# A change to a kernel

A Trainium2 kernel in raw Bass. Each change is traced through the code before it is run; then its result is given, and at the end why.

## The inputs

From the reference program:

~~~python
D_MODEL = 1024
BATCH = 1
SEQ = 512
DEPTH = 1
SB_HEADS = 8
SB_HEAD_DIM = 64
SB_WIDTH = SB_HEADS * SB_HEAD_DIM
SB_BLOCK = 128
POOL_WINDOWS = (2, 4, 8, 16)
POOL_GROUPS = 4
POOL_GROUP_DIM = 64
POOL_WIDTH = POOL_GROUPS * POOL_GROUP_DIM
GM_GROUPS = 4
GM_GROUP_DIM = 64
GM_WIDTH = GM_GROUPS * GM_GROUP_DIM
GM_CHUNK = 128
N_BRANCH = 3
D_FF = 4 * D_MODEL
RMS_EPS = 1e-6
IN_SIZES = (SB_WIDTH, SB_WIDTH, SB_WIDTH, POOL_WIDTH, GM_WIDTH, GM_WIDTH, N_BRANCH * D_MODEL)
D_IN = sum(IN_SIZES)
IN_SPLITS = tuple(int(s) for s in np.cumsum(IN_SIZES)[:-1])
GRID_W = 64
CTX_LEN = 256
N_MOD = 6
DIFF_HEADS = 4
DIFF_DH = 64
DIFF_VD = 2 * DIFF_DH
ATTN_WIDTH = DIFF_HEADS * DIFF_VD
HY_WIDTH = D_MODEL - ATTN_WIDTH
HY_ORDER = 2
HY_DIRS = 2
HY_EMB_DIM = 33
HY_BANDS = (HY_EMB_DIM - 1) // 2
HY_FILTER_ORDER = 64
HY_DECAY_TARGET = 1e-2
HY_FAST_DECAY_PCT = 0.3
HY_SLOW_DECAY_PCT = 1.5
Q_COLS = DIFF_HEADS * 2 * DIFF_DH
K_COLS = Q_COLS
V_COLS = ATTN_WIDTH
D_FF_2 = 2816
def setup_inputs(seed=0):
    out = dict(first_inputs(seed))
    for name, value in second_inputs(seed + 1).items():
        if name != "x":
            out[name + "_2"] = value
    return out
def setup_inputs(seed=0):
    import zlib
    import numpy as np
    out = dict(_drawn_inputs(seed))
    spreads = {}
    factors = {'gm_gain': 4.725,
     'b_spatial': 3.06,
     'ctx_2': 5.292,
     'c_ctx_2': 3.176,
     'b_mod_2': 7.126,
     'norm_mix_2': 8.0,
     'norm_ffn_2': 8.0,
     'lam_q1_2': 64.0,
     'lam_k1_2': 8.0,
     'lam_q2_2': 23.056,
     'lam_k2_2': 8.0,
     'subln_2': 40.313,
     'hy_conv_b_2': 43.025,
     'hy_b1_2': 3.642,
     'hy_b2_2': 2.741,
     'hy_freq_2': 8.0,
     'hy_norm_2': 39.978,
     'ffn_conv_b_2': 44.365,
     'final_norm_2': 2.799}
    for name, (base, spread) in spreads.items():
        noise = np.random.default_rng([zlib.crc32(name.encode()), seed]).standard_normal(out[name].shape)
        drawn = base * np.exp(spread * noise) if base else spread * noise
        out[name] = __import__('jax').numpy.asarray(drawn.astype(out[name].dtype))
    for name, factor in factors.items():
        out[name] = (out[name] * factor).astype(out[name].dtype)
    return out
~~~

## The kernel

This version passes the check below. Parts that the changes do not touch are left out, as marked.

~~~python
import numpy as np
import concourse.bass as bass
from concourse import mybir
from concourse.alu_op_type import AluOpType as ALU
from contextlib import ExitStack
F32 = mybir.dt.float32
F32R = mybir.dt.float32r
ACT = mybir.ActivationFunctionType
P = 128
S = 512
D = 1024
CHUNK = 2048
# ... lines 13 to 18 stand in the diff
MAGIC = 12582912.0
GATES = (8, 20)
# ... lines 21 to 25 left out
    def pack(blocks, kind="w"):
# ... lines 27 to 63 left out
    for hf in range(2):
# ... lines 65 to 109 left out
PLAN = plan()
UNITS, AT, MODS = [], {}, []
# ... lines 112 to 122 left out
NU = len(UNITS)
LAST_UNIT = {j: u for u, (j, _, _) in enumerate(UNITS)}
PRE = [u for u, (j, _, _) in enumerate(UNITS) if PLAN[j][0] == "pre"]
RAW_AT = {}
for _u in range(NU):
    for _i, _m in enumerate(MODS):
        if _m[2] == _u:
            for _h in range(2):
                RAW_AT["mod", _i, _h] = len(RAW_AT)
# ... lines 132 to 140 stand in the diff
class Waits:
    def __init__(self, engine, signal):
        self.engine, self.find, self.past = engine, signal, {}
    def wait_ge(self, name, n):
        s, before = self.find(name)
        if n > 0 and self.past.get(s.name, 0) < before + n:
            self.past[s.name] = before + n
            self.engine.wait_ge(s, before + n)
# ... lines 149 to 160 left out
BEFORE_IT = {f"{n}_{kind}": (kind, sum(k for _, k in names[:i]))
             for kind, names in SHARED.items() for i, (n, _) in enumerate(names)}
CHAINS = {"p_turn": (("p_n1", 8), ("p_n2", 8), ("p_n3", 8), ("p_n5", 4), ("p_n4", 8)),
# ... lines 164 to 170 stand in the diff
          "p_wide": (("p_o", 8), ("p_fo", 16), ("p_o2", 8), ("p_dn", 17)),
          "p_subn": (("p_sn", 4),),
          "high": (("qk_hi", 8), ("mx_hi", 4), ("ot_hi", 4), ("ef_hi", 4), ("g_hi", 12), ("ff_hi", 32), ("qk2_hi", 8),
                   ("ys_hi", 16), ("ug_hi", 22)),
# ... lines 175 to 182 stand in the diff
          "v_x": (("x2", 4), ("x1", 4), ("fin", 4)),
          "v_add": (("o2_xv", 2), ("dn_xv", 3)),
# ... lines 185 to 195 stand in the diff
BEFORE_IT.update({n: (kind, sum(k for _, k in names[:i]))
                  for kind, names in CHAINS.items() for i, (n, _) in enumerate(names)})
def lows(u):
    if u in PRE:
        return f"d_pre{u % SLOTS}", 32 * sum(1 for v in PRE if v <= u and v % SLOTS == u % SLOTS)
    n = sum(1 for v in POOL_LOW if v <= u)
    return ("lo_pool", n) if u in POOL_LOW else ("lo_dve", highs(u) - n)
def highs(u):
    return u + 1 - sum(1 for v in PRE if v <= u)
def mod_steps():
    out, n = [], 0
    for _, m, _ in MODS:
# ... lines 208 to 212 left out
def program(nc, a):
    ctx = ExitStack()
    with ctx:
        base = (nc.sbuf_base + 63) // 64 * 64
        names, sems, BANK = {}, {}, {}
        def at(name, kb, shape, dt=F32):
            names[name] = names.get(name, 0) + 1
            return nc.alloc_sbuf_tensor_at(f"{name}_{names[name]}", shape, dt, offset=base + int(kb * 1024))
# ... lines 221 to 225 left out
        def sem(name):
            return signal(name)[0]
# ... lines 228 to 232 left out
        HTh, HTl = at("HTh", 16, [P, 8, S], F32R), at("HTl", 32, [P, 8, S], F32R)
        TAB = [[at("tab", k, [P, 2, UNIT], F32R) for k in ks] for ks in ((128, 136), (32, 96))]
        RAW = [at("raw", 48 + 4 * i, [P, UNIT]) for i in range(RAWS)]
        WH = [at("wh", 64 + 4 * i, [P, UNIT], F32R) for i in range(SLOTS)]
        WL = [at("wl", 80 + 4 * i, [P, UNIT], F32R) for i in range(SLOTS)]
        FFh, FFl = at("FFh", 96, [P, 16, S], F32R), at("FFl", 128, [P, 16, S], F32R)
# ... lines 239 to 256 left out
        YS = [(at("ysh", k, [P, 2, S], F32R), at("ysl", k + 4, [P, 2, S], F32R)) for k in (0, 8, 168)]
# ... lines 258 to 263 stand in the diff
        TMP = at("TMP", 176, [P, 8, S])
# ... lines 265 to 270 left out
        SMT = at("small", 206.125, [P, 160])
# ... lines 272 to 274 left out
        PS = ctx.enter_context(nc.psum_tensor("PS", [P, 8, S], F32))
# ... lines 276 to 279 left out
        MOD, MODC, SILU = SMT[:, 0:48], SMT[:, 48:64], SMT[:, 64:80]
        AX, AC, AFF = SMT[:, 80:88], SMT[:, 88:96], SMT[:, 96:104]
        LAM, SUBG, LR, SUBR = SMT[:, 104:105], SMT[:, 105:106], SMT[:, 106:110], SMT[:, 110:158]
# ... lines 283 to 286 left out
        def T(k, n=S):
            return TMP[:, k, 0:n]
        def pp(name, i=0, n=1):
            return PPT[:, PP[name][0] + i:PP[name][0] + i + n]
        def f32(x):
            return x.bitcast(F32)
# ... lines 293 to 307 left out
        DIFF = [(h, qb) for h in range(4) for qb in range(4)]
# ... lines 309 to 311 left out
        CONV = ((0, slice(1, 256), slice(0, 255)), (2, slice(0, 255), slice(1, 256)),
# ... lines 313 to 334 left out
        def LOW_DONE(key, k):
# ... lines 336 to 341 stand in the diff
            return slice(256 * hf, 256 * hf + 256)
# ... lines 343 to 348 left out
        def tensor_program(engine):
# ... lines 350 to 352 left out
            at_unit = [-1]
            fresh = [False]
            turns = [tuple(range(8))]
            def bank(key, s, n, among=None):
                among = among or turns[0]
                i = place.get(among, -1) + 1
                place[among] = i
                b = among[i % len(among)]
                if drained[b] is not None:
                    e.wait_ge(drained[b][0], drained[b][1])
                drained[b] = (s, n)
                BANK[key] = b
                return b
            def mm(out, l, r, start, stop):
                return nc.tensor.matmul(out, l, r, start=start, stop=stop, skip_group_check=True)
            def used(i):
                if fresh[0]:
                    fresh[0] = False
                    i.then_inc(sem("w_used"), 1)
            def mm3(out, l, r, start, stop):
                used(mm(out, l[0], r[0], start, False))
                mm(out, l[0], r[1], False, False)
# ... lines 375 to 399 stand in the diff
                for j, k in enumerate(ks):
                    m = mm3(PS[:, b, :], weights(name, k * P, c, occ), xs(k), k == 0, k == ks[-1] and j == len(ks) - 1)
# ... lines 402 to 522 left out
                                m.then_inc(sem("p_sc"), 1)
# ... lines 524 to 773 left out
                r.then_inc(sem("p_ds"), 1)
# ... lines 775 to 916 left out
                            m.then_inc(sem("p_o2"), 1)
# ... lines 918 to 931 left out
                        m.then_inc(sem("p_n4"), 1)
# ... lines 933 to 944 left out
            def up_low(m, q):
                c, out = HALF(0), PS[:, BANK["up", m, q], HALF(0)]
                for k in KT:
                    _, w = (weights if (m, q, k) == (0, 0, 0) else held)("ffn_w_up_2", k * P, 2816 * q + m * P)
# ... lines 949 to 959 left out
            for m, q in FIRST:
                c = HALF(1)
                for k in KT:
                    e.wait_ge(*LOW_HALF(k, 1))
                    i = mm3(PS[:, BANK["up", m, q], c], weights("ffn_w_up_2", k * P, 2816 * q + m * P),
                            (HTh[:, k, c], HTl[:, k, c]), k == 0, k == 7)
# ... lines 966 to 973 stand in the diff
                            i = mm3(PS[:, b, :], weights("ffn_w_up_2", k * P, 2816 * q + m * P), HT(k), k == 0, k == 7)
                        i.then_inc(sem("p_up"), 1)
# ... lines 976 to 983 left out
        def scalar_program(engine):
            e = Waits(engine, signal)
# ... lines 986 to 999 stand in the diff
            def root(out, sums, dim, s, count):
                e.wait_ge(s, count)
# ... lines 1002 to 1018 left out
            def first(k):
                if k < 4:
                    weights(unit("w_in", 0, 1536 + k * P) + SLOTS - 1)
                    e.wait_ge("p_proj", k + 1)
                    ps = PS[:, BANK["proj", k], :]
# ... lines 1024 to 1039 left out
                        **({"scale": 0.125} if j < 4 else {})).then_inc(sem("qk_hi"), 1)
# ... lines 1041 to 1047 left out
                    act(T((4, 5, 4)[k]), T(3), ACT.Sin).then_inc(sem("f_sin"), 1)
# ... lines 1049 to 1289 left out
                act(dh, T(2 + r % 3), ACT.Copy, **({"scale": 0.125} if r < 4 else {})).then_inc(sem("qk2_hi"), 1)
# ... lines 1291 to 1301 left out
                    engine.dma_start(a["xs"].rearrange("(t p) d -> p t d", p=P), X[:, :, :]).then_inc(sem("d_xs"), 16)
# ... lines 1303 to 1338 left out
                    accum_out=ND[n % 4][:, 2 + m:3 + m]).then_inc(sem("df_e"), 1)
# ... lines 1340 to 1398 left out
            for o in range(2):
                for f in range(4):
                    weights(unit("dft_f", 128, f * P, o) + SLOTS - 1)
                    if f == 0 and o == 0:
                        e.wait_ge("sub_v", 4)
                        act(SUBR[:, 16:32], SUBR[:, 16:32], ACT.Sqrt, scale=2.0 ** -8,
                            bias=1e-6 * 2.0 ** -8).then_inc(sem("sub_rt"), 1)
# ... lines 1406 to 1440 left out
            engine.dma_start(X[:, :, :], a["xs"].rearrange("(t p) d -> p t d", p=P)).then_inc(sem("d_xb"), 16)
# ... lines 1442 to 1446 left out
            for k in range(4):
                e.wait_ge("p_n5", k + 1)
                act(O3h[:, k, :], PS[:, BANK["n5", k], :], ACT.Copy, scale=pp("hy_norm_2", k)).then_inc(sem("n5_hi"), 1)
# ... lines 1450 to 1455 left out
            def shifted_half(hf):
# ... lines 1457 to 1469 stand in the diff
                    if k == 3 and hf == 0:
# ... lines 1471 to 1479 left out
            for i in range(4):
# ... lines 1481 to 1484 left out
                else:
# ... lines 1486 to 1509 stand in the diff
                            for c, s in ((0, 7), (1, 12)):
                                cols = slice(256 * c, 256 * c + 256)
# ... lines 1512 to 1517 left out
                            act(half(Y, 3, 0), half(Y, 3, 0), ACT.Copy, scale=NL[:, 23:24]).then_inc(sem("fin_a"), 1)
# ... lines 1519 to 1526 left out
        def vector_program(engine):
            e = Waits(engine, signal)
            tt, ts, stt = nc.vector.tensor_tensor, nc.vector.tensor_scalar, nc.vector.scalar_tensor_tensor
            low, summed = [0], [0]
            def modulation(i, h):
                _, m, _ = MODS[i]
                j, c = RAW_AT["mod", i, h], 2 * m + h
                r = RAW[j % RAWS][:, :]
                e.wait_ge(f"d_raw{j % RAWS}", 16 * (j // RAWS + 1))
                e.wait_ge("d_sc", 16)
                if m < 8:
# ... lines 1538 to 1540 left out
                    e.wait_ge("mod_acc", MOD_STEPS[i] - 4 + 2 * h)
                    stt(TMP[:, 6:8, :].rearrange("p a n -> p (a n)"), r, 1.0, BC[0][:, :], ALU.mult, ALU.mult,
# ... lines 1543 to 1558 stand in the diff
                    low[0] += 1
            for i in range(4):
# ... lines 1561 to 1563 left out
                ts(Y[:, i, :], X[:, i, :], N1[:, 12 + i:13 + i], None, ALU.mult).then_inc(sem("n1_xn"), 1)
            e.wait_ge("d_c", 16)
            for k in KT:
                e.wait_ge("n1_hi", k + 1)
                stt(HTl[:, k, :], PS[:, BANK["n1", k], :], pp("g_mix_pre", k), f32(HTh[:, k, :]), ALU.mult,
                    ALU.subtract).then_inc(sem("n1_lo"), 1)
# ... lines 1570 to 1585 left out
            def filter_layer(l):
                ps, y, n = PS[:, BANK["filt", l], :], T(3), T((4, 5, 4)[l])
# ... lines 1588 to 1651 left out
                stt(x, z, 0.0, x, ALU.max, ALU.add).then_inc(sem("sb_sp"), 1)
# ... lines 1653 to 1655 left out
                nc.vector.tensor_copy(SPH[h % 2][:, o], x).then_inc(sem("sb_ph"), 1)
# ... lines 1657 to 1947 left out
                    nc.vector.reduce_max(r[:, m:m + 1], s, axis=mybir.AxisListType.X, negate=True).then_inc(sem("df_mx"), 1)
# ... lines 1949 to 1952 left out
                nc.vector.reciprocal(q, r[:, 2:4]).then_inc(sem("df_r"), 1)
                e.wait_ge("df_r", 2 * n + 1)
                e.wait_ge("lam_v", 5)
                ts(r[:, 4:5], r[:, 2:3], q[:, 1:2], LAM, ALU.mult, ALU.mult).then_inc(sem("df_r"), 1)
# ... lines 1957 to 2056 left out
            def out_2(i, n):
                q = 4 * n + i
                x = half(X, i, n)
                e.wait_ge("p_o2", q + 1)
# ... lines 2061 to 2068 left out
            def shifted_half(hf):
                c = HALF(hf)
                def close(k):
# ... lines 2072 to 2085 stand in the diff
                    if k == 3 and hf == 0:
                        total(N4, 2, "n4_v", "o2_sq")
                for k in (6, 7):
                    close(k)
            def scaled_n4(i):
                factor(N4, i, "n4_v", "n4_rt")
                ts(XN4[:, i, :], X[:, i, :], N4[:, 20 + i:21 + i], None, ALU.mult).then_inc(sem("n4_xn"), 1)
# ... lines 2093 to 2112 left out
            def last_tile():
# ... lines 2114 to 2116 left out
                for c in range(2):
                    cols, wide = slice(256 * c, 256 * c + 256), slice(S + 256 * c, S + 256 * c + 256)
                    e.wait_ge("p_dn", 16 + c)
# ... lines 2120 to 2129 left out
                e.wait_ge("nl_rt", 4)
                nc.vector.reciprocal(NL[:, 23:24], NL[:, 19:20]).then_inc(sem("nl_v"), 1)
# ... lines 2132 to 2152 stand in the diff
                        x = half(X, i, n)
                        if c == 15:
                            last_tile()
                            continue
                        e.wait_ge("p_dn", c + 1)
# ... lines 2158 to 2170 left out
        def gpsimd_program(engine):
            e = Waits(engine, signal)
# ... lines 2173 to 2185 stand in the diff
            def load_pre(u):
                k, i = u % SLOTS, PRE.index(u)
                e.wait_ge("w_used", u - SLOTS + 1)
                engine.dma_start(WH[k][:, :], a["wd"][i, 0]).then_inc(sem(f"d_pre{k}"), 16)
                engine.dma_start(WL[k][:, :], a["wd"][i, 1]).then_inc(sem(f"d_pre{k}"), 16)
# ... lines 2191 to 2206 left out
            nc.gpsimd.memset(DEC[0:1, :].rearrange("p (o d c) -> p o d c", o=2, d=2)[:, :, 1, :], 0.0).then_inc(sem("dec0"), 1)
# ... lines 2208 to 2215 left out
                    tt(T(k), T(3), T(5), op).then_inc(sem("tap_ed"), 1)
# ... lines 2217 to 2220 left out
                tt(dst[pr, j, sh:], src[pr, j, sh:], src[pr, j, :S - sh], ALU.add).then_inc(sem("pg"), 1)
                e.wait_ge("pg", grown[0] + 1)
                nc.gpsimd.tensor_copy(dst[pr, j, 0:sh], src[pr, j, 0:sh]).then_inc(sem("pg"), 1)
# ... lines 2224 to 2235 left out
                tt(src[pr, j, 0:16], src[pr, j, 0:16], cnt[pr, j, :], ALU.mult).then_inc(sem("pg"), 1)
# ... lines 2237 to 2239 left out
                                    fill=0.0, base=0, channel_multiplier=-1).then_inc(sem("pg"), 1)
# ... lines 2241 to 2252 left out
                tt(z, z, GU[:, j, :], ALU.mult).then_inc(sem("mx_gu"), 1)
# ... lines 2254 to 2264 left out
                tt(BC[m][:, S:], EG[3 * m + 1], EG[3 * m + 2], ALU.add).then_inc(sem("eg_add"), 1)
# ... lines 2266 to 2268 left out
                tt(x[0], x[0], x[1], ALU.add).then_inc(sem("g_add"), 1)
                e.wait_ge("g_mul", 3 * q + 3)
                e.wait_ge("g_add", 2 * q + 1)
                tt(x[0], x[0], x[2], ALU.add).then_inc(sem("g_add"), 1)
# ... lines 2273 to 2335 left out
            for hf in range(2):
# ... lines 2337 to 2349 stand in the diff
                    e.wait_ge("n4_xn", 4)
# ... lines 2351 to 2353 left out
        def sync_program(engine):
            e = Waits(engine, signal)
            loaded = [0]
            def load():
                n = loaded[0]
                kind, x, h = LOADS[n]
                if n >= RAWS:
# ... lines 2361 to 2368 stand in the diff
                    order, odd, _ = PLAN[j][1][0][0]
                    for k in (0, 1, 6, 7):
                        e.wait_ge(f"d_tap{k}", 64)
                    engine.dma_start(RAW[r][:, :].rearrange("p (t c) -> p t c", t=2),
                                     a["taps"][order, odd, :, o // S:o // S + 2, :]).then_inc(sem(f"d_raw{r}"), 16)
                else:
                    engine.dma_start(RAW[r][:, :w], a["ws"][j, :, o:o + w]).then_inc(sem(f"d_raw{r}"), 16)
                loaded[0] += 1
            def weights(upto):
                while loaded[0] < len(LOADS):
                    kind, x, _ = LOADS[loaded[0] - RAWS]
                    if (x if kind == "unit" else MODS[x][2]) > upto:
                        return
                    load()
# ... lines 2383 to 2385 left out
            engine.dma_start(PPT[:, :], a["pp"]).then_inc(sem("d_c"), 16)
# ... lines 2387 to 2516 left out
    tl = np.linspace(0.0, 1.0, L, dtype=np.float32)
# ... lines 2518 to 2546 left out
    at = np.arange(256)
# ... lines 2548 to 2551 left out
def kernel(**inputs):
# ... lines 2553 to 2563 left out
    for j, (kind, blocks) in enumerate(chunks):
# ... lines 2565 to 2574 left out
        at = 0
# ... lines 2576 to 2607 left out
    args = {k: nc.dram_tensor("in_" + k, list(v.shape), F32, kind="ExternalInput").ap() for k, v in arrays.items()}
    args["out"] = nc.dram_tensor("out", [S, D], F32, kind="ExternalOutput").ap()
    args["kd"] = nc.dram_tensor("kd", [2, 4, P, 2, S], F32, kind="Internal").ap()
    args["taps"] = nc.dram_tensor("taps", [2, 2, P, 4, S], F32, kind="Internal").ap()
# ... lines 2612 to 2614 left out
    args["xs"] = nc.dram_tensor("xs", [S, D], F32, kind="Internal").ap()
# ... lines 2616 to 2619 left out
~~~

## The check

Each version is built for the chip and then run in the instruction-level simulator with its race detector on. The run must end, and the outputs must be finite and agree with the reference within bounds. A version can fail by a data race, a semaphore race, a deadlock, NaN or inf, wrong values, a read of memory that it has not written, or a refusal by the build. The simulator fills memory that was never written with NaN and refuses most reads of bytes that still belong to an earlier tile.

## Change 1, to the kernel above

~~~diff
--- before.py
+++ after.py
@@ -13,6 +13,9 @@
 UNIT = 1024
 SLOTS = 4
 RAWS = 4
+HALFSLOT = 512
+SEVEN = range(3, 22)
+LEAD = 5
 EARLY = 2
 AHEAD = 8
 BEFORE = 8
@@ -132,9 +135,64 @@
     if _u not in PRE:
         RAW_AT["unit", _u, 0] = len(RAW_AT)
 LOADS = list(RAW_AT)
-POOL_LOW = [u for u in range(NU) if u not in PRE and (
-    u < 2 or AT["w_in_2", 0, 1536][0][0] + SLOTS - 1 <= u < AT["w_out_2", 0, 0][0][0] + SLOTS - 1
-    or any(u == AT[x][0][0] for x in (((0, 1, 2), 0, 0), ((1, 1, 2), 0, 0), ("w_ff_in", 0, 0))))]
+RUNS = (range(3, 12), range(12, 22))
+PAIR = {m: tuple(AT["ffn_w_up_2", 0, o + m * P][0][0] for o in (0, 2816)) for m in SEVEN}
+PAIR_OF = {u: (m, x) for m, us in PAIR.items() for x, u in enumerate(us)}
+def uses():
+    out = []
+    for u in range(NU):
+        if u not in PAIR_OF:
+            out.append(("unit", u))
+            continue
+        m, x = PAIR_OF[u]
+        if x:
+            continue
+        run = RUNS[m in RUNS[1]]
+        out.append(("A11", m))
+        if m > run[0]:
+            out += [("S4", m - 1), ("A22", m - 1)]
+        out += [(n, m) for n in ("S2", "A12", "S1", "S3")]
+        if m == run[-1]:
+            out += [("S4", m), ("A22", m)]
+    return out
+USES = uses()
+NUSE = len(USES)
+USE = {x: j for j, x in enumerate(USES)}
+def places():
+    at, out, last, free = 0, [], {}, []
+    for j, (kind, _) in enumerate(USES):
+        n = 2 if kind == "unit" else 1
+        at += at % n
+        out.append((at // 2 % SLOTS, at % 2 * HALFSLOT))
+        free.append(max(last.get((at + i) % (2 * SLOTS), -1) for i in range(n)) + 1)
+        for i in range(n):
+            last[(at + i) % (2 * SLOTS)] = j
+        at += n
+    return out, free
+PLACE, FREE = places()
+def ahead(j):
+    i = j
+    while i + 1 < NUSE and i + 1 <= j + LEAD and FREE[i + 1] <= j:
+        i += 1
+    return i
+def ahead_of(u):
+    return ahead(USE["unit", u])
+def sums():
+    out = []
+    for run in RUNS:
+        out += [(n, run[0]) for n in ("S1", "S3", "S2")]
+        for m in run:
+            out.append(("S4", m))
+            if m + 1 in run:
+                out += [(n, m + 1) for n in ("S1", "S3", "S2")]
+    return out
+SUMS = sums()
+def summed_at(n, m):
+    return "w_sum", SUMS.index((n, m)) + 1
+POOL_LOW = [j for j in range(NUSE) if j not in PRE and (
+    j < 2 or AT["w_in_2", 0, 1536][0][0] + SLOTS - 1 <= j < AT["w_out_2", 0, 0][0][0] + SLOTS - 1
+    or any(j == AT[x][0][0] for x in (((0, 1, 2), 0, 0), ((1, 1, 2), 0, 0), ("w_ff_in", 0, 0)))
+    or USES[j][0] == "A22")]
 KT = range(8)
 def unit(name, r, c, occ=0):
     return AT[name, r, c][occ][0]
@@ -164,7 +222,7 @@
           "p_first": (("p_proj", 4), ("p_gmv", 4), ("p_qk", 8), ("p_v", 4)),
           "p_side": (("p_filt", 3), ("p_tap", 16), ("p_mix", 4)),
           "p_early": (("p_eg", 6), ("p_eb", 4), ("p_ef", 2)),
-          "p_score": (("p_sc", 24), ("p_ds", 16)),
+          "p_score": (("p_sc", 24), ("p_ds", 16), ("p_part", 76)),
           "p_weight": (("p_lk", 24), ("p_dt", 16)),
           "p_value": (("p_val", 24), ("p_dv", 16)),
           "p_narrow": (("p_ff", 32), ("p_up", 44)),
@@ -175,8 +233,8 @@
           "low": (("qk_lo", 8), ("mx_lo", 4), ("ot_lo", 4), ("g_lo", 12), ("qk2_lo", 8)),
           "v_side": (("f_red", 21), ("tap_mul", 16), ("pg_pool", 4), ("gm_nv", 4), ("mx_z", 2)),
           "v_gate": (("eg_raw", 6), ("eg_mul", 4), ("ef_v", 8), ("g_mul", 18)),
-          "v_score": (("sb_sp", 24), ("df_mx", 32)),
-          "v_split": (("sb_ph", 24), ("df_r", 32)),
+          "v_score": (("sb_sp", 24), ("df_mx", 32), ("part_v", 76)),
+          "v_split": (("sb_ph", 24), ("df_r", 32), ("t_lo", 4)),
           "v_weight": (("sb_pl", 24), ("df_w", 16)),
           "v_narrow": (("ff_sq", 32), ("uc_v", 154), ("fin_y", 3)),
           "v_wide": (("o_y", 8), ("fo_y", 16), ("o2_v", 8), ("dn_v", 17)),
@@ -185,11 +243,11 @@
           "v_sub": (("sub_v", 7), ("o2_lo", 4)),
           "a_first": (("proj_ev", 4), ("gmv_ev", 4), ("v_ev", 4), ("fo_c", 8)),
           "a_sig": (("eg_sig", 6), ("g_sig", 18)),
-          "a_filt": (("f_sin", 3), ("dec", 4)),
+          "a_filt": (("f_sin", 3), ("dec", 4), ("part_cp", 38)),
           "a_narrow": (("ff_relu", 32), ("up_a", 22), ("fin_a", 1)),
-          "a_exp": (("sb_e2", 24), ("df_e", 32)),
-          "g_side": (("dec0", 1), ("tap_ed", 16), ("pg", 17), ("mx_gu", 2)),
-          "g_sum": (("eg_add", 2), ("g_add", 12)),
+          "a_exp": (("sb_e2", 24), ("df_e", 32), ("t_hi", 4)),
+          "g_side": (("dec0", 1), ("tap_ed", 16), ("pg", 17), ("mx_gu", 2), ("t_sum", 4)),
+          "g_sum": (("eg_add", 2), ("g_add", 12), ("w_sum", 76)),
           "g_wide": (("o2_xp", 6), ("dn_xp", 14)),
           "p_qk2": (("p_q2", 4), ("p_kx", 4)),
           "low_pool": (("ff_lo", 32), ("ys_lo", 16), ("ug_lo", 22))}
@@ -258,6 +316,12 @@
         O3h, O3l = at("O3h", 152, [P, 4, S], F32R), at("O3l", 160, [P, 4, S], F32R)
         XN3, XN4 = at("xn3", 168, [P, 4, S]), at("xn4", 96, [P, 4, D])
         Y = at("Y", 160, [P, 4, D])
+        Z4 = at("z4", 112, [P, 8, S])
+        TF = [at("tf", 136 + 4 * i, [P, 4, 256]) for i in range(4)]
+        TH = [(at("th", k, [P, 4, 256], F32R), at("tl", k + 4, [P, 4, 256], F32R)) for k in (152, 160, 168, 120)]
+        S1W = at("s1w", 200, [P, HALFSLOT])
+        P1C = [at("p1c", 202 + i, [P, 256]) for i in range(2)]
+        P5C = at("p5c", 204, [P, 256])
         V1 = at("V1", 160, [P, 4, S])
         W4 = at("w4", 168, [P, D])
         NEG = at("neg", 202, [P, 2, P], F32R)
@@ -336,6 +400,32 @@
             return key + ("_lp" if k % 4 == 1 else "_lo"), NORM_LOW(k)
         def LOW_HALF(k, hf):
             return ("n4_lp", 2 * hf + k // 4 + 1) if k % 4 == 1 else ("n4_lo", 6 * hf + k + 1 - (k + 2) // 4)
+        def source(n, m):
+            a, b = (RAW[RAW_AT["unit", u, 0] % RAWS] for u in PAIR[m])
+            return {"A11": a[:, 0:HALFSLOT], "A12": a[:, HALFSLOT:], "A22": b[:, HALFSLOT:], "S1": S1W[:, :],
+                    "S2": a[:, 0:HALFSLOT], "S3": b[:, 0:HALFSLOT], "S4": a[:, HALFSLOT:]}[n]
+        def raw_ready(u):
+            i = RAW_AT["unit", u, 0]
+            return f"d_raw{i % RAWS}", 16 * (i // RAWS + 1)
+        def slot(j):
+            k, o = PLACE[j]
+            n = UNITS[USES[j][1]][2] if USES[j][0] == "unit" else HALFSLOT
+            return WH[k][:, o:o + n], WL[k][:, o:o + n]
+        def at_step(m, i):
+            n, back = (("A11", 0), ("S4", 1), ("A22", 1), ("S2", 0), ("A12", 0), ("S1", 0), ("S3", 0))[i]
+            if back and m - 1 not in RUNS[m in RUNS[1]]:
+                return USE["A11", m]
+            return USE[n, m - back]
+        def UP_AHEAD(m, o):
+            j = ahead_of(unit("ffn_w_up_2", 0, o + m * P))
+            return min(j, USE["A11", SEVEN[0]]) if m < 2 else j
+        def PART(m, i):
+            return "p_part", 4 * (m - SEVEN[0]) + i + 1
+        def COPIED(m, i):
+            return "part_cp", 2 * (m - SEVEN[0]) + i + 1
+        def ADDED(m, i):
+            return "part_v", 4 * (m - SEVEN[0]) + i + 1
+        LEFT_HALF, RIGHT_HALF = slice(0, 256), slice(256, 512)
         def Z_HALF(k, hf):
             return "n4_za" if k % 4 > 1 else "n4_zv", 4 * hf + 2 * (k // 4) + k % 2 + 1
         def HALF(hf):
@@ -375,25 +465,30 @@
                 return mm(out, l[1], r[0], False, stop)
             def tp(out, in_):
                 return nc.tensor.transpose(out, in_, IDENT)
+            def begin(j):
+                if j != at_unit[0]:
+                    assert j == at_unit[0] + 1
+                    at_unit[0] = j
+                    fresh[0] = j > 0
+                    s, n_low = lows(j)
+                    e.wait_ge(s, n_low)
             def weights(name, r, c, occ=0):
                 u, o, n = AT[name, r, c][occ]
-                if u != at_unit[0]:
-                    assert u == at_unit[0] + 1
-                    at_unit[0] = u
-                    fresh[0] = u > 0
-                    s, n_low = lows(u)
-                    e.wait_ge(s, n_low)
-                k = u % SLOTS
+                j = USE["unit", u]
+                begin(j)
+                k = PLACE[j][0]
                 return WH[k][:, o:o + n], WL[k][:, o:o + n]
             def held(name, r, c):
                 u, o, n = AT[name, r, c][0]
-                e.wait_ge(*lows(u))
-                k = u % SLOTS
+                j = USE["unit", u]
+                e.wait_ge(*lows(j))
+                k = PLACE[j][0]
                 return WH[k][:, o:o + n], WL[k][:, o:o + n]
             def high(name, r, c):
                 u, o, n = AT[name, r, c][0]
-                e.wait_ge("w_hi", highs(u))
-                return WH[u % SLOTS][:, o:o + n]
+                j = USE["unit", u]
+                e.wait_ge("w_hi", highs(j))
+                return WH[PLACE[j][0]][:, o:o + n]
             def tile(h, l, k):
                 return h[:, k, :], l[:, k, :]
             def group(b, name, c, xs, ks, occ=0):
@@ -966,8 +1061,49 @@
                 i.then_inc(sem("p_up"), 1)
             early_banks = tuple(BANK["up", m, q] for m, q in FIRST)
             turns[0] = tuple(x for x in range(8) if x not in early_banks) + early_banks
+            def product(n, m, out, xs, start):
+                begin(USE[n, m])
+                h, l = slot(USE[n, m])
+                for k in range(4):
+                    c = slice(k * P, (k + 1) * P)
+                    i = mm3(out, (h[:, c], l[:, c]), xs(k), start and k == 0, k == 3)
+                return i
+            def quarter(k0, c):
+                return lambda k: (HTh[:, k0 + k, c], HTl[:, k0 + k, c])
+            def turned(i):
+                def xs(k):
+                    e.wait_ge("t_lo", i + 1)
+                    return TH[i][0][:, k, :], TH[i][1][:, k, :]
+                return xs
+            def up_bank(m, q, c):
+                return PS[:, BANK["up", m, q], c]
+            def seven_first(m):
+                for q in range(2):
+                    bank(("up", m, q), "uc_v", 7 * m + 6 + q)
+                product("A11", m, up_bank(m, 0, LEFT_HALF), quarter(0, HALF(0)), True).then_inc(sem("p_part"), 1)
+            def seven_rest(m):
+                product("S2", m, up_bank(m, 1, RIGHT_HALF), turned(1), True).then_inc(sem("p_part"), 1)
+                e.wait_ge(*COPIED(m, 0))
+                product("A12", m, up_bank(m, 0, LEFT_HALF), quarter(4, HALF(0)), False)
+                product("S1", m, up_bank(m, 0, RIGHT_HALF), turned(0), True).then_inc(sem("p_part"), 1)
+                e.wait_ge(*ADDED(m, 0))
+                product("S3", m, up_bank(m, 1, LEFT_HALF), turned(2), True).then_inc(sem("p_part"), 1)
+            def seven_last(m):
+                e.wait_ge(*ADDED(m, 1))
+                product("S4", m, up_bank(m, 0, RIGHT_HALF), quarter(4, HALF(1)), False).then_inc(sem("p_up"), 1)
+                e.wait_ge(*ADDED(m, 3))
+                product("A22", m, up_bank(m, 1, LEFT_HALF), turned(3), False).then_inc(sem("p_up"), 1)
             for first_m, count in ((0, 12), (12, 10)):
+                run = RUNS[first_m > 0]
                 for m in range(first_m, first_m + count):
+                    if m in run:
+                        seven_first(m)
+                        if m > run[0]:
+                            seven_last(m - 1)
+                        seven_rest(m)
+                        if m == run[-1]:
+                            seven_last(m)
+                        continue
                     for q in range(2 if m > 1 else 0):
                         b = bank(("up", m, q), "uc_v", 7 * m + (6 if q == 0 else 7))
                         for k in KT:
@@ -986,14 +1122,21 @@
             act = nc.scalar.activation
             done = [0]
             def weights(upto):
-                while done[0] <= min(upto, NU - 1):
-                    u = done[0]
-                    if u not in PRE:
+                while done[0] <= min(upto, NUSE - 1):
+                    j = done[0]
+                    kind, u = USES[j]
+                    if kind != "unit":
+                        if kind[0] == "A":
+                            e.wait_ge(*raw_ready(PAIR[u][kind == "A22"]))
+                        else:
+                            e.wait_ge(*summed_at(kind, u))
+                        e.wait_ge("w_used", FREE[j])
+                        act(slot(j)[0], source(kind, u), ACT.Copy).then_inc(sem("w_hi"), 1)
+                    elif u not in PRE:
                         i, n = RAW_AT["unit", u, 0], UNITS[u][2]
-                        e.wait_ge(f"d_raw{i % RAWS}", 16 * (i // RAWS + 1))
-                        if u >= SLOTS:
-                            e.wait_ge("w_used", u - SLOTS + 1)
-                        act(WH[u % SLOTS][:, :n], RAW[i % RAWS][:, :n], ACT.Copy).then_inc(sem("w_hi"), 1)
+                        e.wait_ge(*raw_ready(u))
+                        e.wait_ge("w_used", FREE[j])
+                        act(slot(j)[0], RAW[i % RAWS][:, :n], ACT.Copy).then_inc(sem("w_hi"), 1)
                     done[0] += 1
             def tables(name):
                 nc.scalar.preload_act_table_set(name)
@@ -1457,13 +1600,11 @@
                 c = HALF(hf)
                 def close(k):
                     e.wait_ge(*Z_HALF(k, hf))
-                    act(HTh[:, k, c], T(4 + k % 4)[:, c], ACT.Copy).then_inc(sem("n4_hi"), 1)
+                    act(HTh[:, k, c], Z4[:, k, c], ACT.Copy).then_inc(sem("n4_hi"), 1)
                 for k in KT:
                     if k % 4 > 1:
                         e.wait_ge("p_n4", 4 * hf + k // 2 + 1)
-                        if k >= 4:
-                            e.wait_ge(*LOW_HALF(k - 4, hf))
-                        act(T(4 + k % 4)[:, c], PS[:, BANK["n4", hf, k // 2], HALF(k % 2)], ACT.Identity,
+                        act(Z4[:, k, c], PS[:, BANK["n4", hf, k // 2], HALF(k % 2)], ACT.Identity,
                             scale=AFF[:, k:k + 1], bias=MOD[:, 24 + k:25 + k]).then_inc(sem("n4_za"), 1)
                     if k > 1:
                         close(k - 2)
@@ -1486,24 +1627,70 @@
                     root(N4[:, 16 + i:17 + i], N4[:, 8 + i:9 + i], D, "n4_v", 2 * i + 1).then_inc(sem("n4_rt"), 1)
             weights(u + SLOTS + 3)
             shifted_half(1)
+            def centre(m):
+                e.wait_ge("p_up", 2 * m + 1)
+                e.wait_ge("ug_lo", m - 3)
+                act(T(m % 4), PS[:, BANK["up", m, 0], :], ACT.Identity, scale=pp("ffn_conv_w_2", 22 + m),
+                    bias=pp("ffn_conv_b_2", m)).then_inc(sem("up_a"), 1)
+            def gelu(m):
+                e.wait_ge("uc_v", 7 * m + 6)
+                act(T(m % 4), T(m % 4), ACT.Gelu).then_inc(sem("up_g"), 1)
+            def gated_high(m, first_m):
+                e.wait_ge("uc_v", 7 * m + 7)
+                if first_m:
+                    e.wait_ge("p_dn", 8)
+                act(FFh[:, m - first_m, :], T(m % 4), ACT.Copy).then_inc(sem("ug_hi"), 1)
+            def turned_high(i):
+                e.wait_ge("t_sum", 4 if i == 3 else i + 1)
+                e.wait_ge("p_o2", 8)
+                if i == 3:
+                    e.wait_ge("n4_lo", 12)
+                    e.wait_ge("n4_lp", 4)
+                act(TH[i][0][:, :, :], TF[i][:, :, :], ACT.Copy).then_inc(sem("t_hi"), 1)
+            def kept(m, i):
+                e.wait_ge(*PART(m, 2 * i))
+                if i == 0:
+                    act(P1C[m % 2][:, :], PS[:, BANK["up", m, 0], LEFT_HALF], ACT.Copy).then_inc(sem("part_cp"), 1)
+                else:
+                    if m > SEVEN[0]:
+                        e.wait_ge(*ADDED(m - 1, 3))
+                    act(P5C[:, :], PS[:, BANK["up", m, 0], RIGHT_HALF], ACT.Copy).then_inc(sem("part_cp"), 1)
             for first_m, count in ((0, 12), (12, 10)):
-                for m in range(first_m, first_m + count):
-                    weights(unit("ffn_w_up_2", 0, 2816 + m * P) + SLOTS - 1)
-                    e.wait_ge("p_up", 2 * m + 1)
-                    e.wait_ge("ug_lo", m - 3)
-                    z = T(m % 4)
-                    act(z, PS[:, BANK["up", m, 0], :], ACT.Identity, scale=pp("ffn_conv_w_2", 22 + m),
-                        bias=pp("ffn_conv_b_2", m)).then_inc(sem("up_a"), 1)
-                    e.wait_ge("uc_v", 7 * m + 6)
-                    act(z, z, ACT.Gelu).then_inc(sem("up_g"), 1)
-                    e.wait_ge("uc_v", 7 * m + 7)
-                    if first_m:
-                        e.wait_ge("p_dn", 8)
-                    act(FFh[:, m - first_m, :], z, ACT.Copy).then_inc(sem("ug_hi"), 1)
+                run = RUNS[first_m > 0]
+                for m in range(first_m, run[0]):
+                    weights(UP_AHEAD(m, 2816))
+                    centre(m)
+                    gelu(m)
+                    gated_high(m, first_m)
+                    if m < 2:
+                        for i in (2 * m, 2 * m + 1):
+                            turned_high(i)
+                for m in run:
+                    back = m > run[0]
+                    weights(ahead(at_step(m, 0)))
+                    kept(m, 0)
+                    weights(ahead(at_step(m, 1)))
+                    if back:
+                        centre(m - 1)
+                    weights(ahead(at_step(m, 3)))
+                    if back:
+                        gelu(m - 1)
+                    weights(ahead(at_step(m, 4)))
+                    kept(m, 1)
+                    weights(ahead(at_step(m, 5)))
+                    if back:
+                        gated_high(m - 1, first_m)
+                    weights(ahead(at_step(m, 6)))
+                m = run[-1]
+                weights(ahead(USE["S4", m]))
+                centre(m)
+                weights(ahead(USE["A22", m]))
+                gelu(m)
+                gated_high(m, first_m)
                 if first_m:
                     tables("sqrt_and_others")
                 for n in range(2):
-                    weights(unit("ffn_w_down_2", (first_m + count - 1) * P, n * S) + SLOTS - 1)
+                    weights(ahead_of(unit("ffn_w_down_2", (first_m + count - 1) * P, n * S)))
                     for i in range(4 if first_m else 0):
                         q = 4 * n + i
                         if q == 7:
@@ -1543,16 +1730,20 @@
                         accum_out=MODC[:, c:c + 1]).then_inc(sem("mod_acc"), 1)
                 stt(r, r, 1.0, SC[:, :], ALU.mult, ALU.mult, accum_out=MOD[:, c:c + 1]).then_inc(sem("mod_acc"), 1)
             def weights(upto):
-                while low[0] <= min(upto, NU - 1):
+                while low[0] <= min(upto, NUSE - 1):
                     u = low[0]
                     begun = summed[0] < len(MODS) and MODS[summed[0]][2] == u
                     if begun:
                         modulation(summed[0], 0)
                     if u not in POOL_LOW and u not in PRE:
-                        n, k = UNITS[u][2], u % SLOTS
+                        h, l = slot(u)
+                        kind, x = USES[u]
                         e.wait_ge("w_hi", highs(u))
-                        tt(WL[k][:, :n], RAW[RAW_AT["unit", u, 0] % RAWS][:, :n], f32(WH[k][:, :n]),
-                           ALU.subtract).then_inc(sem("lo_dve"), 1)
+                        if kind == "unit":
+                            tt(l, RAW[RAW_AT["unit", x, 0] % RAWS][:, :UNITS[x][2]], f32(h),
+                               ALU.subtract).then_inc(sem("lo_dve"), 1)
+                        else:
+                            tt(l, source(kind, x), f32(h), ALU.subtract).then_inc(sem("lo_dve"), 1)
                     if begun:
                         modulation(summed[0], 1)
                         summed[0] += 1
@@ -2072,14 +2263,12 @@
                     if k % 4 == 1:
                         return
                     e.wait_ge("n4_hi", 8 * hf + k + 1)
-                    tt(HTl[:, k, c], T(4 + k % 4)[:, c], f32(HTh[:, k, c]), ALU.subtract).then_inc(sem("n4_lo"), 1)
+                    tt(HTl[:, k, c], Z4[:, k, c], f32(HTh[:, k, c]), ALU.subtract).then_inc(sem("n4_lo"), 1)
                 for k in KT:
                     if k % 4 < 2:
                         e.wait_ge("p_n4", 4 * hf + k // 2 + 1)
                         e.wait_ge("ax", 3)
-                        if k >= 4:
-                            e.wait_ge(*LOW_HALF(k - 4, hf))
-                        ts(T(4 + k % 4)[:, c], PS[:, BANK["n4", hf, k // 2], HALF(k % 2)], AFF[:, k:k + 1],
+                        ts(Z4[:, k, c], PS[:, BANK["n4", hf, k // 2], HALF(k % 2)], AFF[:, k:k + 1],
                            MOD[:, 24 + k:25 + k], ALU.mult, ALU.add).then_inc(sem("n4_zv"), 1)
                     if k > 1:
                         close(k - 2)
@@ -2132,21 +2321,69 @@
                 e.wait_ge("nl_v", 9)
                 e.wait_ge("fin_y", 3)
                 ts(y[:, S:], y[:, S:], NL[:, 23:24], None, ALU.mult).then_inc(sem("fin"), 1)
+            def up_conv(m):
+                z, ps = T(m % 4), PS[:, BANK["up", m, 0], :]
+                e.wait_ge("up_a", m + 1)
+                for i, (w, do, di) in enumerate(CONV):
+                    e.wait_ge("uc_v", 7 * m + i)
+                    stt(z[:, do], ps[:, di], pp("ffn_conv_w_2", 22 * w + m), z[:, do], ALU.mult,
+                        ALU.add).then_inc(sem("uc_v"), 1)
+            def up_gate(m):
+                e.wait_ge("up_g", m + 1)
+                e.wait_ge("p_up", 2 * m + 2)
+                tt(T(m % 4), T(m % 4), PS[:, BANK["up", m, 1], :], ALU.mult).then_inc(sem("uc_v"), 1)
+            def turned_low(i):
+                e.wait_ge("t_hi", i + 1)
+                tt(TH[i][1][:, :, :], TF[i][:, :, :], f32(TH[i][0][:, :, :]), ALU.subtract).then_inc(sem("t_lo"), 1)
+            def first_sum(m):
+                v = P1C[m % 2][:, :]
+                e.wait_ge(*COPIED(m, 0))
+                e.wait_ge(*PART(m, 1))
+                tt(v, PS[:, BANK["up", m, 1], RIGHT_HALF], v, ALU.add).then_inc(sem("part_v"), 1)
+            def second_sum(m):
+                x, v = PS[:, BANK["up", m, 0], RIGHT_HALF], P1C[m % 2][:, :]
+                e.wait_ge(*COPIED(m, 1))
+                e.wait_ge(*ADDED(m, 0))
+                tt(x, x, v, ALU.add).then_inc(sem("part_v"), 1)
+            def last_sums(m):
+                x, y = PS[:, BANK["up", m, 1], LEFT_HALF], PS[:, BANK["up", m, 1], RIGHT_HALF]
+                e.wait_ge(*PART(m, 3))
+                tt(x, x, P1C[m % 2][:, :], ALU.add).then_inc(sem("part_v"), 1)
+                e.wait_ge(*ADDED(m, 2))
+                tt(y, x, P5C[:, :], ALU.add).then_inc(sem("part_v"), 1)
             for first_m, count in ((0, 12), (12, 10)):
-                for m in range(first_m, first_m + count):
-                    z, ps = T(m % 4), PS[:, BANK["up", m, 0], :]
-                    weights(unit("ffn_w_up_2", 0, m * P) + SLOTS - 1)
-                    e.wait_ge("up_a", m + 1)
-                    for i, (w, do, di) in enumerate(CONV):
-                        e.wait_ge("uc_v", 7 * m + i)
-                        stt(z[:, do], ps[:, di], pp("ffn_conv_w_2", 22 * w + m), z[:, do], ALU.mult,
-                            ALU.add).then_inc(sem("uc_v"), 1)
-                    weights(unit("ffn_w_up_2", 0, 2816 + m * P) + SLOTS - 1)
-                    e.wait_ge("up_g", m + 1)
-                    e.wait_ge("p_up", 2 * m + 2)
-                    tt(z, z, PS[:, BANK["up", m, 1], :], ALU.mult).then_inc(sem("uc_v"), 1)
+                run = RUNS[first_m > 0]
+                for m in range(first_m, run[0]):
+                    weights(UP_AHEAD(m, 0))
+                    up_conv(m)
+                    weights(UP_AHEAD(m, 2816))
+                    up_gate(m)
+                    if m in (1, 2):
+                        for i in (2 * m - 2, 2 * m - 1):
+                            turned_low(i)
+                for m in run:
+                    back = m > run[0]
+                    if back:
+                        last_sums(m - 1)
+                    weights(ahead(at_step(m, 0)))
+                    weights(ahead(at_step(m, 1)))
+                    if back:
+                        up_conv(m - 1)
+                    weights(ahead(at_step(m, 3)))
+                    first_sum(m)
+                    weights(ahead(at_step(m, 4)))
+                    if back:
+                        up_gate(m - 1)
+                    weights(ahead(at_step(m, 5)))
+                    second_sum(m)
+                m = run[-1]
+                last_sums(m)
+                weights(ahead(USE["S4", m]))
+                up_conv(m)
+                weights(ahead(USE["A22", m]))
+                up_gate(m)
                 for n in range(2):
-                    weights(unit("ffn_w_down_2", (first_m + count - 1) * P, n * S) + SLOTS - 1)
+                    weights(ahead_of(unit("ffn_w_down_2", (first_m + count - 1) * P, n * S)))
                     for i in range(4):
                         q = 4 * n + i
                         c = (8 if first_m else 0) + q
@@ -2173,13 +2410,17 @@
             tt = nc.gpsimd.tensor_tensor
             low = [0]
             def weights(upto):
-                while low[0] <= min(upto, NU - 1):
+                while low[0] <= min(upto, NUSE - 1):
                     u = low[0]
                     if u in POOL_LOW:
-                        n, k = UNITS[u][2], u % SLOTS
+                        h, l = slot(u)
+                        kind, x = USES[u]
                         e.wait_ge("w_hi", highs(u))
-                        tt(WL[k][:, :n], RAW[RAW_AT["unit", u, 0] % RAWS][:, :n], f32(WH[k][:, :n]),
-                           ALU.subtract).then_inc(sem("lo_pool"), 1)
+                        if kind == "unit":
+                            tt(l, RAW[RAW_AT["unit", x, 0] % RAWS][:, :UNITS[x][2]], f32(h),
+                               ALU.subtract).then_inc(sem("lo_pool"), 1)
+                        else:
+                            tt(l, source(kind, x), f32(h), ALU.subtract).then_inc(sem("lo_pool"), 1)
                     if u in PRE:
                         load_pre(u)
                     low[0] += 1
@@ -2337,13 +2578,67 @@
                 for k in (1, 5):
                     c = HALF(hf)
                     e.wait_ge("n4_hi", 8 * hf + k + 1)
-                    tt(HTl[:, k, c], T(5)[:, c], f32(HTh[:, k, c]), ALU.subtract).then_inc(sem("n4_lp"), 1)
+                    tt(HTl[:, k, c], Z4[:, k, c], f32(HTh[:, k, c]), ALU.subtract).then_inc(sem("n4_lp"), 1)
                     weights(unit("ffn_w_up_2", 0, 0))
+            def gated_low(m, first_m):
+                e.wait_ge("ug_hi", m + 1)
+                if m == 4:
+                    e.wait_ge("t_lo", 4)
+                tt(FFl[:, m - first_m, :], T(m % 4), f32(FFh[:, m - first_m, :]), ALU.subtract).then_inc(sem("ug_lo"), 1)
+            def shared_sums():
+                b11, b12 = Z4[:, 0:4, HALF(0)], Z4[:, 0:4, HALF(1)]
+                b21, b22 = Z4[:, 4:8, HALF(0)], Z4[:, 4:8, HALF(1)]
+                t1, t2, t3, t4 = (x[:, :, :] for x in TF)
+                e.wait_ge("p_o2", 8)
+                e.wait_ge("n4_zv", 8)
+                e.wait_ge("n4_za", 8)
+                tt(t1, b12, b11, ALU.subtract).then_inc(sem("t_sum"), 1)
+                e.wait_ge("t_sum", 1)
+                tt(t2, b22, t1, ALU.subtract).then_inc(sem("t_sum"), 1)
+                tt(t3, b22, b12, ALU.subtract).then_inc(sem("t_sum"), 1)
+                e.wait_ge("t_sum", 2)
+                tt(t4, b21, t2, ALU.subtract).then_inc(sem("t_sum"), 1)
+            def weight_s1_s3(m):
+                s1, s3 = source("S1", m), source("S3", m)
+                e.wait_ge(*raw_ready(PAIR[m][1]))
+                if m > SEVEN[0]:
+                    e.wait_ge(*lows(USE["S1", m - 1]))
+                    e.wait_ge(*summed_at("S2", m - 1))
+                else:
+                    e.wait_ge("p_n4", 8)
+                tt(s1, s3, source("A22", m), ALU.add).then_inc(sem("w_sum"), 1)
+                e.wait_ge(*raw_ready(PAIR[m][0]))
+                e.wait_ge(*summed_at("S1", m))
+                tt(s3, source("A11", m), s3, ALU.subtract).then_inc(sem("w_sum"), 1)
+            def weight_s2(m):
+                e.wait_ge(*lows(USE["A11", m]))
+                e.wait_ge(*summed_at("S3", m))
+                tt(source("S2", m), source("S1", m), source("A11", m), ALU.subtract).then_inc(sem("w_sum"), 1)
+            def weight_s4(m):
+                e.wait_ge(*lows(USE["A12", m]))
+                e.wait_ge(*summed_at("S2", m))
+                tt(source("S4", m), source("A12", m), source("S2", m), ALU.subtract).then_inc(sem("w_sum"), 1)
             for first_m, count in ((0, 12), (12, 10)):
-                for m in range(first_m, first_m + count):
-                    e.wait_ge("ug_hi", m + 1)
-                    tt(FFl[:, m - first_m, :], T(m % 4), f32(FFh[:, m - first_m, :]), ALU.subtract).then_inc(sem("ug_lo"), 1)
+                run = RUNS[first_m > 0]
+                if first_m == 0:
+                    shared_sums()
+                    gated_low(0, 0)
+                    weight_s1_s3(run[0])
+                    weight_s2(run[0])
+                for m in run:
+                    weight_s4(m)
+                    if m - 2 >= first_m:
+                        gated_low(m - 2, first_m)
+                    if m + 1 in run:
+                        weight_s1_s3(m + 1)
+                        weight_s2(m + 1)
+                    weights(USE["A22", m])
+                for m in run[-2:]:
+                    gated_low(m, first_m)
                 for q in range(6 if first_m else 8):
+                    if first_m == 0 and q == 4:
+                        weight_s1_s3(RUNS[1][0])
+                        weight_s2(RUNS[1][0])
                     x = half(X, q % 4, q // 4)
                     c = (8 if first_m else 0) + q
                     e.wait_ge("dn_v", c + 1)
@@ -2361,8 +2656,12 @@
                     was, y, g = LOADS[n - RAWS]
                     if was == "mod":
                         e.wait_ge("mod_acc", MOD_STEPS[y] - (1 - g) * (2 if MODS[y][1] < 8 else 1))
+                    elif y in PAIR_OF:
+                        m, b = PAIR_OF[y]
+                        for op in (("S3", "A22") if b else ("S4",)):
+                            e.wait_ge(*lows(USE[op, m]))
                     else:
-                        e.wait_ge(*lows(y))
+                        e.wait_ge(*lows(USE["unit", y]))
                 j, o, w = (MODS[x][0], h * UNIT, UNIT) if kind == "mod" else UNITS[x]
                 r = n % RAWS
                 if PLAN[j][0] == "taps":
~~~

### Trace

1. The hunks in order.
- Constants HALFSLOT, SEVEN (m 3..21) and LEAD 5.
- USES/PLACE/FREE/SUMS replace unit numbers by "uses". POOL_LOW is restated in uses.
- CHAINS gains p_part 76, part_v 76, t_lo 4, part_cp 38, t_hi 4, t_sum 4, w_sum 76.
- New SBUF: Z4 112-128, TF 136-152, TH 152-176 and 120-128, S1W 200-202, P1C 202-204, P5C 204-205 (KB).
- Helpers source/slot/at_step.
- Tensor: seven half-size products per m.
- Scalar, vector and gpsimd loops are rewritten. Z4 replaces T(4..7). RAW reuse waits change.

2. Algebra. S1=A21+A22, S2=S1-A11, S3=A11-A21, S4=A12-S2. T1=B12-B11, T2=B22-T1, T3=B22-B12, T4=B21-T2.
- Bank 0 left is A11·B11 + A12·B21.
- Bank 0 right is S1·T1 + U2 + S4·B22, with U2 = A11·B11 + S2·T2 in P1C.
- Bank 1 left is S3·T3 + U2 + A22·T4. Bank 1 right is U3 + P5C.

These are the Winograd outputs with the sign of T4 folded in. `turned(1)`, `turned(0)`, `turned(2)`, `turned(3)` match S2, S1, S3, A22. The values are right.

3. Do the start flags clear something still being accumulated? The Trainium skill (PSUM) states that `first_mm` clears the bits of the whole bank in the written quadrants, not the data. Bank 0: A11 starts left, A12 accumulates left, and only then S1 starts right. S4 later adds on the right, where S1 set the bits; vector's `tt(x, x, v, ALU.add)` leaves bits alone. Bank 1: S2 starts right, S3 starts left, A22 adds left; the right half gets no further matmul. A12 before S1 is the order this needs, and the code has it.

4. Bank collisions. ACT `kept(m,0)` reads bank 0 after PART(m,0), and A12 waits COPIED(m,0). DVE `first_sum` reads bank 1 after PART(m,1); S3 waits ADDED(m,0). `kept(m,1)` reads bank 0 after PART(m,2); `second_sum` waits COPIED(m,1); S4 waits ADDED(m,1). `last_sums` waits PART(m,3); A22 waits ADDED(m,3). `centre` waits p_up 2m+1, the conv waits up_a, the gate waits p_up 2m+2. No pair remains open. Each VectorE add has one PSUM input and one SBUF input, except `tt(y, x, P5C)`, which also has one PSUM input. PSUM writes are fp32.

5. P1C/P5C reuse. kept(m,0) rewrites P1C[m%2], last read by last_sums(m-2). PE ran seven_last(m-2), which waits ADDED(m-2,3), before A11 of m, whose PART ACT waits on. P5C waits ADDED(m-1,3) outright. Both are closed.

6. Semaphore counts. p_part order on PE is A11, S2, S1, S3 for each m, so PART i=0..3 agrees; m=21 ends at 4·18+4=76. part_v for m=21 also ends at 76, part_cp at 38. w_sum order: SUMS gives S1,S3,S2 of 3, then S4(3), S1,S3,S2 of 4; gpsimd issues exactly that. p_up: 4+2+38=44. Each chained name follows its predecessors on the same engine.

7. Weight slots. In a run each use takes half a slot, so FREE[j]=j-7 mid-run. With j0 = A11 of m=3, the halves h0..h4 displace units j0-4, j0-4, j0-3, j0-3, j0-2, giving FREE j0-3, j0-3, j0-2, j0-2, j0-1. `used` bumps w_used to j at the first matmul of use j, and the skill says matmuls start and complete in program order, so the slot is finished. Run one has 63 uses; the next unit skips a half, and its FREE covers h56 and h57. Closed.

8. RAW halves rewritten in place. weight_s2 overwrites A11 after `lows(USE["A11", m])` and S3's sum; weight_s4 overwrites A12 after lows(A12). S1W of m waits lows(S1,m-1) and the sum S2(m-1). Reloading a waits lows(S4), which on DVE follows the lows of A11, S2 and A12. Reloading b waits S3 on DVE and A22 on the pool. All readers are covered.

9. Can the lookahead deadlock? Mid-run let A11_m=J. ACT in iteration m-1 at step 5 converts up to J+3 = S2_m. That needs w_sum S2_m, hence lows(J). DVE lowers J at step 4 of iteration m-1 (ahead(J-3)=J+2), after ACT's own step 4 raised it. gpsimd's gated_low(m-3) before it needs ug_hi from ACT's iteration m-2. No cycle.

First trip: at m=2 ACT goes up to j0+4; S2_3 needs lows(A11_3), done by DVE in m=1 thanks to UP_AHEAD's cap at j0. gated_low(0) needs ug_hi 1, already issued.

Second run: DVE at n=1 converts S2_12, and gpsimd makes it at q==4, before waiting dn_v 5; dn_v 1..4 come from n=0. Closed.

10. Memory overlaps. FFh of run one spans 96-120, so TH[3] at 120 is clear of it. FFl spans 128-152 over TF; `if m == 4: e.wait_ge("t_lo", 4)` guards index 4 at 136 onward. TH[3] lies on Z4 k 4..7; `turned_high(3)` waits t_sum 4, n4_lo 12 and n4_lp 4. Z4 under FFh 8..11 is ordered by those same ACT waits. O3 under TH[0..1] is guarded by p_o2 8. Run two uses FFh to 116 and FFl to 148.

11. The removed LOW_HALF waits protected T(4+k%4) reuse between k-4 and k. Z4 has one place per k and half, so nothing is reused. shared_sums waits n4_zv 8 and n4_za 8, the full 4 per half.

12. TH[1], TH[2] share 160-176 with Y and W4 and must live through m=21. Y's printed late uses are the final normalisation. The lines that load W4, and the earlier tenants of 200-205, are left out and decide nothing here.

13. Forecast: the riskiest new access is ACT's TH[3] write over Z4, closed by `t_sum` 4, `n4_lo` 12 and `n4_lp` 4. The in-place RAW sums are closed by `lows` and `summed_at`. No printed line leaves a fault; the remaining doubt is the unprinted tenants of 160-176 and 200-205. A pass is forecast.

Verdict before the run: it passes the check (chance of passing: 71 in 100).

### Result

The version passed the check. It also gave the right result on a Trainium2 chip.

## Why change 1 passed

A near version failed with a data race:

~~~text
PsumBankConflict: PSUM bank conflict (core 0): DVE READ(PS) and the earlier PE WRITE(PS) both use PSUM bank 7, partitions 0-31, and nothing orders them: the earlier instruction is PE instruction #5419 and engine DVE is only synchronized with PE instructions through #5407.
Prior Instruction I-6305 :  PE Matmult out=[dt.float32@PS_set+3584:[[4096, 128], [1, 256]]] in=[dt.float32r@th_3_132_set+768:[[1024, 128], [1, 256]], dt.float32r@wl_3_76_set+384:[[1024, 128], [1, 128]]] start_tensor_calc=False stop_tensor_calc=True tile_size=(128, 128) tile_position=(0, 0)  update:S[s_p_score]++1
[cut]
~~~

From that version to this one (the hunks that bear on the fault; 3 others are left out):

~~~diff
--- before.py
+++ after.py
@@ -152,5 +152,5 @@
         if m > run[0]:
             out += [("S4", m - 1), ("A22", m - 1)]
-        out += [(n, m) for n in ("A12", "S1", "S2", "S3")]
+        out += [(n, m) for n in ("S2", "A12", "S1", "S3")]
         if m == run[-1]:
             out += [("S4", m), ("A22", m)]
@@ -1080,8 +1083,9 @@
                 product("A11", m, up_bank(m, 0, LEFT_HALF), quarter(0, HALF(0)), True).then_inc(sem("p_part"), 1)
             def seven_rest(m):
+                product("S2", m, up_bank(m, 1, RIGHT_HALF), turned(1), True).then_inc(sem("p_part"), 1)
                 e.wait_ge(*COPIED(m, 0))
                 product("A12", m, up_bank(m, 0, LEFT_HALF), quarter(4, HALF(0)), False)
                 product("S1", m, up_bank(m, 0, RIGHT_HALF), turned(0), True).then_inc(sem("p_part"), 1)
-                product("S2", m, up_bank(m, 1, RIGHT_HALF), turned(1), True).then_inc(sem("p_part"), 1)
+                e.wait_ge(*ADDED(m, 0))
                 product("S3", m, up_bank(m, 1, LEFT_HALF), turned(2), True).then_inc(sem("p_part"), 1)
             def seven_last(m):
@@ -1645,5 +1649,5 @@
                 act(TH[i][0][:, :, :], TF[i][:, :, :], ACT.Copy).then_inc(sem("t_hi"), 1)
             def kept(m, i):
-                e.wait_ge(*PART(m, i))
+                e.wait_ge(*PART(m, 2 * i))
                 if i == 0:
                     act(P1C[m % 2][:, :], PS[:, BANK["up", m, 0], LEFT_HALF], ACT.Copy).then_inc(sem("part_cp"), 1)
@@ -2332,9 +2336,11 @@
                 e.wait_ge("t_hi", i + 1)
                 tt(TH[i][1][:, :, :], TF[i][:, :, :], f32(TH[i][0][:, :, :]), ALU.subtract).then_inc(sem("t_lo"), 1)
-            def first_sums(m):
-                x, y, v = PS[:, BANK["up", m, 0], RIGHT_HALF], PS[:, BANK["up", m, 1], RIGHT_HALF], P1C[m % 2][:, :]
+            def first_sum(m):
+                v = P1C[m % 2][:, :]
                 e.wait_ge(*COPIED(m, 0))
-                e.wait_ge(*PART(m, 2))
-                tt(v, y, v, ALU.add).then_inc(sem("part_v"), 1)
+                e.wait_ge(*PART(m, 1))
+                tt(v, PS[:, BANK["up", m, 1], RIGHT_HALF], v, ALU.add).then_inc(sem("part_v"), 1)
+            def second_sum(m):
+                x, v = PS[:, BANK["up", m, 0], RIGHT_HALF], P1C[m % 2][:, :]
                 e.wait_ge(*COPIED(m, 1))
                 e.wait_ge(*ADDED(m, 0))
@@ -2365,9 +2371,10 @@
                         up_conv(m - 1)
                     weights(ahead(at_step(m, 3)))
+                    first_sum(m)
+                    weights(ahead(at_step(m, 4)))
                     if back:
                         up_gate(m - 1)
-                    weights(ahead(at_step(m, 4)))
-                    first_sums(m)
                     weights(ahead(at_step(m, 5)))
+                    second_sum(m)
                 m = run[-1]
                 last_sums(m)
~~~

The easiest place to break is PSUM bank sharing. S2's product fills the right half of the `up` m, q=1 bank and S3's fills the left half, and vector reads the right half in between. `e.wait_ge(*ADDED(m, 0))` before `product("S3", ...)` holds PE until `first_sum`, waiting on `PART(m, 1)`, has finished that read.

The near version lacked that wait. Its `first_sums` waited for `COPIED(m, 0)` and for `PART(m, 2)`, which was S2 in the old order A11, S1, S2, S3, and then read bank 1's right half while S3 was free to start. The message fits: the PE output at element 3584 = 7·512 is the left half of bank 7; `th_3` is `TH[2]`, the operand of S3; and #5407 to #5419 is 12 instructions, exactly S3's 4·3 matmuls. The DVE instruction is not named; it is likely that first add.

The rule is in the message and on the PSUM page: two engines may not use one bank × quadrant together, even in different columns. Moving S2 before the copy wait lets the add overlap A12 and S1. Elsewhere `COPIED(m, 0)`, `ADDED(m, 1)` and `ADDED(m, 3)` hold PE at its remaining crossings, and the start flags fall in an order that clears no open sum.

The trace in hindsight. The forecast was right. Step 4 decided it: it names "S3 waits ADDED(m,0)", the very line the near version lacked; step 3 rightly closes the flag order.

Step 12 is false in "the earlier tenants of 200-205, are left out": `NEG = at("neg", 202, [P, 2, P], F32R)` is printed, and its 1024 bytes are the bytes of `P1C[0]`. Step 13 speaks only of "unprinted tenants of 160-176": XN3, V1, O3l, Y and W4 are printed there, though most of their uses are left out. Step 9 is false in "DVE lowers J at step 4": ahead(J-4) is J+1, so ACT raises J and DVE lowers it already at step 3 of iteration m-1; its conclusion stands. Step 4's "except" is empty: `tt(y, x, P5C)` too has one PSUM input and one SBUF input.

The pass settles those overlaps for the checker. Steps 6 and 9 rest partly on left-out lines: the `FIRST` list, and how the `ffn_w_down_2` blocks are packed into units.

To carry over. When a change splits one PSUM bank into halves filled by separate products, check that every vector or scalar read of one half is ordered before the next matmul into the other half, not only after the matmul that it reads.
